# A change to a kernel

A Trainium2 kernel in raw Bass. Each change is traced through the code before it is run; then its result is given, and at the end why.

## The inputs

From the reference program:

~~~python
D_MODEL = 1024
BATCH = 1
SEQ = 256
DEPTH = 1
DEC_BATCH = 8
DEC_SEQ = 8
PAST_LEN = 2048
PAGE_SIZE = 128
MIX_WIDTH = D_MODEL
LRU_WIDTH = MIX_WIDTH // 2
SGU_WIDTH = MIX_WIDTH - LRU_WIDTH
HEAD_DIM = 64
LRU_HEADS = LRU_WIDTH // HEAD_DIM
SGU_HEADS = SGU_WIDTH // HEAD_DIM
N_OUT_GROUPS = MIX_WIDTH // HEAD_DIM
CHUNK = 128
CONV_WIDTH = 4
LRU_C = 8.0
IN_COLS = 2 * LRU_WIDTH + 2 * SGU_WIDTH
N_EXPERTS = 64
TOP_K = 8
EXPERT_DIM = D_MODEL // 4
SHARED_DIM = D_MODEL // 4
ROUTED_SCALE = 2.5
EPS = 1e-6
kernel_name = 'hymba_style_rglru_sgu_moe_adaln_step'
~~~

The reference program's inputs, by name, type and shape:

~~~text
x_prompt: float32 [1, 256, 1024]
x_sample: float32 [8, 8, 1024]
c_prompt: float32 [1, 1024]
c_sample: float32 [8, 1024]
state_lru_h: float32 [1, 8, 512]
state_conv: float32 [1, 8, 3, 512]
ada_w: float32 [1, 1024, 6144]
ada_b: float32 [1, 6144]
norm_mix_g: float32 [1, 1024]
norm_ffn_g: float32 [1, 1024]
w_in: float32 [1, 1024, 2048]
conv_w: float32 [1, 4, 512]
conv_b: float32 [1, 512]
gate_r_w: float32 [1, 8, 64, 64]
gate_r_b: float32 [1, 512]
gate_i_w: float32 [1, 8, 64, 64]
gate_i_b: float32 [1, 512]
lru_lambda: float32 [1, 512]
sgu_norm_g: float32 [1, 512]
sgu_w: float32 [1, 8, 128, 128]
sgu_b: float32 [1, 8, 128]
out_norm_g: float32 [1, 1024]
w_out: float32 [1, 1024, 1024]
router_w: float32 [1, 1024, 64]
router_bias: float32 [1, 64]
exp_w_gate: float32 [1, 64, 1024, 256]
exp_w_up: float32 [1, 64, 1024, 256]
exp_w_down: float32 [1, 64, 256, 1024]
shared_w_gate: float32 [1, 1024, 256]
shared_w_up: float32 [1, 1024, 256]
shared_w_down: float32 [1, 256, 1024]
final_norm_g: float32 [1024]
~~~

## The kernel

This version passes the check below. Parts that the changes do not touch are left out, as marked.

~~~python
from contextlib import ExitStack
import concourse.bass as bass
from concourse import mybir
F32 = mybir.dt.float32
U32 = mybir.dt.uint32
BF16 = mybir.dt.bfloat16
I32 = mybir.dt.int32
ALU = mybir.AluOpType
ACT = mybir.ActivationFunctionType
AX = mybir.AxisListType.X
P = 128
D = 1024
KT = D // P
NPR = 256
NB, NT = 8, 8
T = NPR + NB * NT
TILES = [(0, 128), (128, 128), (256, 64)]
W = 512
CW = 4
CT = W // P
NE = 64
FE = 256
NSEQ = 9
EPS = 1e-6
HALF = D // 2
OOB = 2 * D
SLOTS = 4
# ... lines 28 to 32 left out
def build(nc, io):
    with ExitStack() as ctx:
# ... lines 35 to 42 left out
        gu = [sb(f"gu{s}", [P, KT, 512]) for s in range(SLOTS)]
        dn = sb("dn", [P, SLOTS, 2 * D])
        x = sb("x", [P, 3, D])
        xn = sb("xn", [P, 3, D])
        xT = sb("xT", [P, KT, T])
        mb = sb("mb", [P, 2, 2, D])
        gmod = sb("gmod", [P, 2, D])
        gn = sb("gn", [P, D])
        sh = sb("sh", [P, 3, D])
        et = sb("et", [P, 7296])
        ident = sb("ident", [P, P])
        ones = sb("ones", [P, P])
# ... lines 55 to 59 left out
        chT = sb("chT", [P, CT, 41])
        small = sb("small", [P, 64])
        wrt = sb("wrt", [P, KT, NE])
# ... lines 63 to 69 left out
        hc = sb("hc", [P, CT, 36])
        dnf = dn[:, :, :].rearrange("p s n -> p (s n)")
        def lru(n):
            return dnf[:, n * 1280:(n + 1) * 1280].rearrange("p (c t) -> p c t", c=CT)
        xc, rr, aa, ii, dd, ga = (lru(n) for n in range(6))
# ... lines 75 to 94 left out
        hrow = shf[:, 2560:3072]
        xnf = xn[:, :, :].rearrange("p t n -> p (t n)")
        us = xnf[:, 0:1536].rearrange("p (t n) -> p t n", t=3)
# ... lines 98 to 103 left out
        up = part(512)
        hid_f = part(512)
        hid = hid_f.rearrange("p (s j f) -> p s j f", s=2, j=2)
# ... lines 107 to 116 stand in the diff
        mbf = mb[:, :, :, :].rearrange("p a b n -> p (a b n)")
        score = mbf[:, 0:192].rearrange("p (t e) -> p t e", t=3)
# ... lines 119 to 121 left out
        pos = mbf[:, 768:960].rearrange("p (t e) -> p t e", t=3)
# ... lines 123 to 126 left out
        rsc = mbf[:, 1408:1420]
# ... lines 128 to 138 stand in the diff
        ld_piece = [sem(f"ld_piece{i}") for i in range(SLOTS)]
        ld_gu = [sem(f"ld_gu{i}") for i in range(SLOTS)]
        ld_dn = [sem(f"ld_dn{i}") for i in range(SLOTS)]
        ld_shared_gu, ld_shared_dn = sem("ld_shared_gu"), sem("ld_shared_dn")
# ... lines 143 to 157 left out
        SH_NO = NP
        E_NO = NP + 1
        SH_SLOT = SH_NO % SLOTS
# ... lines 161 to 171 left out
        def dslot(u):
# ... lines 173 to 191 stand in the diff
        vrs = small[:, 9:12]
        s8 = small[:, 12:16]
# ... lines 194 to 198 left out
        def mb_view(w, g):
            return mb[0:P if w == 0 else 64, :, w, :].rearrange("p a (j g n) -> p a j g n", j=2, g=4)[:, :, :, g, :]
        def gmod_view(w, g):
            return gmod[0:P if w == 0 else 64, w, :].rearrange("p (j g n) -> p j g n", j=2, g=4)[:, :, g, :]
        def bc_view(b, n):
            return bank[b][0:n, :].rearrange("p (a j n) -> p a j n", a=2, j=2)
        block = ctx.enter_context(nc.Block())
        @block.sync
        def _(sync):
# ... lines 208 to 239 left out
            def load_dn(r, i, u):
# ... lines 241 to 245 left out
                sync.dma_start(dn[:, dslot(u), :], ed[i * U + u]).then_inc(ld_dn[dslot(u)], 16)
            def back(i, u):
# ... lines 248 to 254 stand in the diff
                load_dn(0, 0, u)
# ... lines 256 to 283 left out
            for t, (t0, n) in enumerate(TILES):
                sync.wait_ge(s["out_done"], t + 1)
                dst = io["y_prompt"][0, t0:t0 + n, :] if t < 2 else io["y_sample"].rearrange("b t n -> (b t) n")
# ... lines 287 to 291 left out
        def _(pool):
# ... lines 293 to 304 left out
            for g in range(4):
                pool.wait_ge(s["spreads"], 2 * g + 2)
                pool.affine_select(out=spread_p[:, :], in_=spread_p[:, :], compare_op=ALU.not_equal, fill=1.0, base=-32 * g,
                                   pattern=[[0, P]], channel_multiplier=1).then_inc(s["spreads"], 1)
# ... lines 309 to 314 stand in the diff
            pool.wait_ge(s["ld_wsn"], 16 * NB)
# ... lines 316 to 394 left out
        def _(act):
            nl = [0]
            def link(ins):
                nl[0] += 1
                ins.then_inc(act_link, 1)
# ... lines 400 to 410 stand in the diff
            act.wait_ge(s["sumsq_v"], 2)
            for t, (t0, n) in enumerate(TILES):
# ... lines 413 to 418 stand in the diff
            for r0, src in rows:
# ... lines 420 to 432 left out
            for b in range(NB):
# ... lines 434 to 443 stand in the diff
                return prj_bank((kind, n))
            act.wait_ge(s["conv_step"], 1)
# ... lines 446 to 472 left out
            def gelu(kind, dst):
                for t, (t0, n) in enumerate(TILES):
                    b = prj(kind, t)
                    if t < 2:
                        act.activation(dst[:, t, :], b[:, :], ACT.Gelu_apprx_tanh).then_inc(s["prj_evac"], 1)
                    else:
                        act.activation(dst[0:64, 2, 0:FE], b[0:64, 0:FE], ACT.Gelu_apprx_tanh).then_inc(s["gelu_half"], 1)
                        act.activation(dst[0:64, 2, FE:W], b[64:P, 0:FE], ACT.Gelu_apprx_tanh).then_inc(s["prj_evac"], 1)
            gelu("v", vv)
            act.wait_ge(s["gelu_half"], 1)
            for t, (t0, n) in enumerate(TILES):
                act.wait_ge(s["prj_evac"], prj_no[("v", t)] + 1)
                act.activation(us[0:n, t, :], vv[0:n, t, :], ACT.Square, accum_out=vss[0:n, t:t + 1]).then_inc(s["gv_sq"], 1)
            act.wait_ge(s["v_rs"], 4)
# ... lines 487 to 499 stand in the diff
            for t, (t0, n) in enumerate(TILES):
                if t == 2:
                    act.wait_ge(s["wout_ready"], 5)
                    act.activation(wo_hi, bank[WO_BANK[4]][64:P, :], ACT.Copy).then_inc(s["wo_moved"], 1)
                act.wait_ge(s["x2_done"], t + 1)
# ... lines 505 to 533 stand in the diff
            def gates(r, i, u):
                e = r * NE + i * U + u
                act.wait_ge(s["gu_done"], e + 1)
# ... lines 537 to 540 left out
            def y1(r, i, u):
                e = r * NE + i * U + u
                act.wait_ge(s["y_ready"], e + 1)
                act.wait_ge(s["idx_ready"], e + 1)
                if not (isinstance(e, int) and e < 2):
                    act.wait_ge(scattered[1], 16 * e - 16)
                act.activation(yo[:, u % 2, 1, :], bank[6][:, :], ACT.Copy, scale=pick_out[:, u, 1, 1:2]).then_inc(s["y1_evac"], 1)
# ... lines 548 to 553 stand in the diff
                        y1(r, i if u else i - 1, (u - 1) % U)
# ... lines 555 to 573 left out
        def _(pe):
            def tp_wait(n):
                if TP[n] >= 2:
                    pe.wait_ge(s["tp_evac"], TP[n] - 1)
                return tp_bank(n)
# ... lines 579 to 582 left out
            def ada(j):
                w = piece("ada", j)
                if j >= 2:
                    pe.wait_ge(s["mod_evac"], j - 1)
                for k in range(KT):
                    for g in range(4):
                        mm = pe.matmul(bank[j % 2][32 * g:32 * g + 32, 0:P], cT[:, k, :], w[:, k, g * P:(g + 1) * P],
                                       start=(k == 0), stop=(k == KT - 1))
                mm.then_inc(s["mod_ready"], 1)
# ... lines 592 to 596 left out
            def channels(kind, j):
                w = piece("in", j)
                for c in range(CT):
                    b = prj_wait(kind, c)
                    for k in range(KT):
                        mm = pe.matmul(b[:, 0:T], w[:, k, c * P:(c + 1) * P], xT[:, k, :], start=(k == 0), stop=(k == KT - 1))
                    mm.then_inc(s["prj_ready"], 1)
            def tile_product(b, t, w, width, ks=range(KT)):
                t0, n = TILES[t]
                for k in ks:
                    if t < 2:
                        mm = pe.matmul(b[:, 0:width], xT[:, k, t0:t0 + n], w[:, k, :], start=(k == 0), stop=(k == KT - 1))
                    else:
                        for c in range(2):
                            mm = pe.matmul(b[64 * c:64 * c + 64, 0:width // 2], xT[:, k, t0:t0 + n],
                                           w[:, k, c * width // 2:(c + 1) * width // 2], start=(k == 0), stop=(k == KT - 1))
                return mm
            def tokens(kind, j):
                w = piece("in", j)
                for t in range(3):
                    tile_product(prj_wait(kind, t), t, w, W).then_inc(s["prj_ready"], 1)
# ... lines 618 to 624 left out
            b = tp_wait("c")
            for k in range(KT):
# ... lines 627 to 637 stand in the diff
                        mm = pe.transpose(b[:, k * P:k * P + n], xn[0:n, t, (4 * h + k) * P:(4 * h + k + 1) * P], ident[0:n, 0:n])
# ... lines 639 to 660 stand in the diff
                for c in range(CT):
                    pe.matmul(prj_wait(kind, c)[:, 0:T], wt[:, c, :], xc[:, c, :], start=True, stop=True).then_inc(s["prj_ready"], 1)
# ... lines 663 to 673 left out
            for g in range(4):
                b = 4 + prj_no[("gm", g)] % 4
# ... lines 676 to 682 stand in the diff
            ada(9)
# ... lines 684 to 698 stand in the diff
                for g in range(8):
# ... lines 700 to 710 stand in the diff
                    b = bank[WO_BANK[2 * t + c]] if t < 2 else bank[WO_BANK[4]]
                    if t < 2:
                        for k in ks:
                            mm = pe.matmul(b[:, :], xT[:, k, t0:t0 + n], w[c][:, k, :], start=(k == 0), stop=(k == KT - 1))
                        if ks[-1] == KT - 1:
                            mm.then_inc(s["wout_ready"], 1)
                if t == 2:
                    for k in ks:
                        for c in range(2):
                            mm = pe.matmul(b[64 * c:64 * c + 64, :], xT[:, k, t0:t0 + n], w[c][:, k, :], start=(k == 0), stop=(k == KT - 1))
                    if ks[-1] == KT - 1:
                        mm.then_inc(s["wout_ready"], 1)
# ... lines 723 to 769 stand in the diff
# ... lines 770 to 773 left out
            for q in range(3):
# ... lines 775 to 809 stand in the diff
                    for t, (t0, n) in enumerate(TILES):
# ... lines 811 to 832 left out
            def gate_up(r, i, u, full):
                e = r * NE + i * U + u
                pe.wait_ge(ld_gu[gslot(u)], 8 * (e - u % SLOTS) + 32)
# ... lines 836 to 842 stand in the diff
# ... lines 843 to 850 left out
                blocks(0).then_inc(s["gu_done"], 1)
# ... lines 852 to 858 stand in the diff
                        mm = pe.transpose(bank[4][:, (2 * b + j) * 64:(2 * b + j + 1) * 64], hid[0:64, b, j, :], ident[0:64, 0:64])
# ... lines 860 to 863 left out
            def down(r, i, u, full):
# ... lines 865 to 871 stand in the diff
# ... lines 872 to 881 left out
            def body(r, i, first=False, last=False):
                now = is_full(r, i, 0)
# ... lines 884 to 889 stand in the diff
# ... lines 890 to 894 left out
                    if before is not None:
# ... lines 896 to 904 stand in the diff
# ... lines 905 to 915 left out
        def _(dve):
            nl = [0]
            def link(ins):
                nl[0] += 1
                ins.then_inc(dve_link, 1)
                dve.wait_ge(dve_link, nl[0])
            def tp_get(n):
                dve.wait_ge(s["tp_ready"], TP[n] + 1)
                return tp_bank(n)
# ... lines 925 to 948 left out
            dve.reciprocal(rstd, rstd).then_inc(s["rs_in"], 1)
            def mod(j):
# ... lines 951 to 958 stand in the diff
                dve.scalar_tensor_tensor(mb[0:64, 1, 1, :], mb[0:64, 1, 1, :], 1.0, gn[0:64, :], ALU.add, ALU.mult).then_inc(s["mod_scaled"], 1)
            def normed(t, done, work):
                n = TILES[t][1]
                w = t // 2
# ... lines 963 to 990 stand in the diff
# ... lines 991 to 1029 left out
            dve.tensor_copy(hc[:, :, 12:36].rearrange("p c (b j) -> p c b j", b=NB), xas[:, :, :, NT:SS]).then_inc(s["conv_done"], 1)
# ... lines 1031 to 1033 left out
                dve.tensor_copy(wT[:, 4 * h:4 * h + 4, :], tp_get(f"w{h}")[:, :].rearrange("p (g q) -> p g q", g=4)).then_inc(s["tp_evac"], 1)
# ... lines 1035 to 1064 left out
                dve.tensor_scalar(dd[:, c, :], tp_get(f"g{c}")[:, 0:T], EPS, None, ALU.add).then_inc(s["tp_evac"], 1)
# ... lines 1066 to 1080 left out
            link(dve.tensor_tensor(ga, ga, dd, ALU.mult))
# ... lines 1082 to 1090 stand in the diff
                sq = wnat[0:n, 0:4, :].rearrange("p g q -> p (g q)")
                bs = (bsT if t < 2 else bsS)[0:n, :].rearrange("p (g o) -> p g o", o=1).to_broadcast([n, 8, 64])
                st = 7 * t
                uu = us[0:n, t, :]
# ... lines 1095 to 1100 stand in the diff
                dve.wait_ge(s["yb_step"], st + 2)
                gs = small[0:n, 16:24]
                dve.tensor_reduce(gs, v3(sq), AX, ALU.add).then_inc(s["yb_step"], 1)
# ... lines 1104 to 1107 left out
                dve.wait_ge(s["yb_step"], st + 5)
# ... lines 1109 to 1124 stand in the diff
                for c in range(2):
# ... lines 1126 to 1137 left out
            def norm2(t):
# ... lines 1139 to 1146 left out
                normed(t, "xn_ready", work)
# ... lines 1148 to 1162 stand in the diff
                return ap.rearrange("p (t o) -> p t o", o=1).to_broadcast([P, 3, NE])
            dve.wait_ge(s["sc_done"], 3)
            dve.wait_ge(s["ld_router"], 32)
# ... lines 1166 to 1169 left out
            for t in range(3):
# ... lines 1171 to 1177 stand in the diff
            link(dve.reciprocal(rsc[:, 0:3], rsc[:, 0:3]))
# ... lines 1179 to 1195 left out
            link(dve.tensor_copy(cnt_i[:, NE:NE + 1], cmax))
# ... lines 1197 to 1211 stand in the diff
                    dve.wait_ge(s["sel_ready"], e)
                for t, (t0, n) in enumerate(TILES):
                    ins = dve.tensor_scalar(sel[0:n, t, :], iota_s[0:n, :], pos[0:n, t, bass.ds(i * U + u, 1)], None, ALU.is_equal)
# ... lines 1215 to 1224 left out
                dve.tensor_scalar(idx[:, u, :], pick_out[:, u, :, 0], halfc[:, 0:1], None, ALU.add).then_inc(s["idx_ready"], 1)
            def xt0(r, i, u):
                dve.wait_ge(s["xt_ready"], r * NE + i * U + u + 1)
                dve.tensor_copy(xt[:, 0].rearrange("p k h n -> p (k h n)"), bank[2][:, :]).then_inc(s["xt0_evac"], 1)
# ... lines 1229 to 1240 left out
            def y0(r, i, u):
# ... lines 1242 to 1260 left out
            def rounds(r):
# ... lines 1262 to 1269 stand in the diff
                    dve.wait_ge(s["sh_evac"], 6)
# ... lines 1271 to 1312 left out
def kernel(**inputs):
# ... lines 1314 to 1318 left out
    for name in _INS:
        a = np.ascontiguousarray(inputs[name])
        arrays[f"in_{name}"] = a
        io[name] = nc.dram_tensor(f"in_{name}", a.shape, mybir.dt.from_np(a.dtype), kind="ExternalInput").ap()
    for name, shape in _OUTS:
        io[name] = nc.dram_tensor(f"out_{name}", shape, F32, kind="ExternalOutput").ap()
# ... lines 1325 to 1327 left out
~~~

## The check

Each version is built for the chip and then run in the instruction-level simulator with its race detector on. The run must end, and the outputs must be finite and agree with the reference within bounds. A version can fail by a data race, a semaphore race, a deadlock, NaN or inf, wrong values, a read of memory that it has not written, or a refusal by the build. The simulator fills memory that was never written with NaN and refuses most reads of bytes that still belong to an earlier tile.

## Change 1, to the kernel above

~~~diff
--- before.py
+++ after.py
@@ -107,10 +107,11 @@
         hT = part(256).rearrange("p (s j n) -> p s j n", s=2, j=2)
         sel = part(384).bitcast(BF16).rearrange("p (t n) -> p t n", t=3)
         yo = part(2048).rearrange("p (a s n) -> p a s n", a=2, s=2)
+        xs_pre = dnf[0:64, 5120:5120 + D]
         shid = et[:, o[0] - 768:o[0] - 512]
         shT = et[:, o[0] - 512:o[0] - 256].rearrange("p (j n) -> p j n", j=2)
         sgs = et[:, o[0] - 256:o[0]]
-        up_s = up[0:64, 0:FE]
+        up_s = hid_f[0:64, 0:FE]
         wo_hi = hid_f[0:64, :]
         sqy = et[:, 3072:4096]
         assert o[0] <= 7296
@@ -128,11 +129,11 @@
         bank = [ctx.enter_context(nc.psum_tensor(f"bank{b}", [P, 512], F32)) for b in range(8)]
         names = """v_out consts consts_v cT_zero spreads blk_zero ld_c ld_x ld_ch ld_adab ld_gn ld_rg ld_sgu ld_wsn ld_rows ld_router
             acc_zeroed zero_ready csilu tp_ready tp_evac mod_ready mod_evac sumsq sumsq_v rs_in rstd_ready
-            bc_ready bc_evac_v bc_evac_a gm_in ffn_in gf_ready gf_in up_moved wo_moved mod_scaled xn_done xn_ready xn_free prj_ready prj_evac conv_step conv_done softp softp_exp
+            bc_ready bc_evac_v bc_evac_a gm_in ffn_in gf_ready gf_in up_moved wo_moved mod_scaled xn_done xn_done_s xn_ready xn_free prj_ready prj_evac conv_step conv_done softp softp_exp
             gates_done expd lru_den lru_sqrt lru_u lru_h ya_sq gms_eps gms_sqrt ya_done msk gv_sq v_rs v_sqrt v_done
             yb_step yb_sqrt out_small_ready out_small wout_ready x2_done x2_sq rs2_in rs2 sc_done route_step routed
             logit_done mask_done tok_written sh_ready sh_act sh_hid sh_down_ready sh_evac final_gn gf_back
-            xg_zero gelu_half sel_built sel_ready idx_ready gate_ready xt_ready xt0_evac xt1_evac gu_done sg_evac up_evac hid_ready
+            xg_zero h_ready h_evac x_pre pool_step gelu_half sel_built sel_ready idx_ready gate_ready xt_ready xt0_evac xt1_evac gu_done sg_evac up_evac hid_ready
             ht_ready ht_evac y_ready y0_evac y1_evac pool_go pad_set pos_shifted flags
             fin_step pre_done fin_sq fin_rs out_done gn_ffn gn_fin hc_done mix_free vq""".split()
         s = {n: sem(n) for n in names}
@@ -173,19 +174,19 @@
             return (1 + u) % SLOTS
         TP = {}
         for n in (["c"] + [f"x{t}{h}" for t in range(3) for h in range(2)] + ["ch", "w0", "w1", "ws"]
-                  + [f"g{c}" for c in range(CT)] + ["s0", "s1", "s2", "hc"] + ["y0", "y1", "y2"]
-                  + [f"z{t}{h}" for t in range(3) for h in range(2)] + ["logit", "pos"] + ["h0", "h1", "h2"]):
+                  + [f"g{c}" for c in range(CT)] + ["s0", "s1", "s2", "y0", "y1", "y2", "hc"]
+                  + [f"z{t}{h}" for t in range(3) for h in range(2)] + ["pos"]):
             TP[n] = len(TP)
         def tp_bank(n):
             return bank[2 + TP[n] % 2]
         PRJ = ([("xa", c) for c in range(CT)] + [("ga", c) for c in range(CT)] + [("r", c) for c in range(CT)]
                + [("i", c) for c in range(CT)] + [("gm", g) for g in range(4)] + [("v", t) for t in range(3)]
-               + [("u", t) for t in range(3)] + [("fp", g) for g in range(4)] + [("fs", g) for g in range(4)])
+               + [("fp", g) for g in range(4)] + [("fs", g) for g in range(4)] + [("u", t) for t in range(3)])
         prj_no = {n: i for i, n in enumerate(PRJ)}
         def prj_bank(n):
             return bank[4 + prj_no[n] % 4]
         WO_BANK = [4, 5, 6, 7, 0]
-        GF_BANK = [1, 7, 0, 6]
+        GF_BANK = [1, 5, 0, 6]
         rstd = small[:, 0:3]
         ssq = small[:, 3:6]
         vss = small[:, 6:9]
@@ -248,7 +249,7 @@
                 return (i, u - 1) if u else (i - 1, U - 1)
             for u in range(3):
                 load_gu(0, 0, u)
-            sync.wait_ge(s["ya_done"], 4 * CT)
+            sync.wait_ge(s["ya_done"], CT)
             sync.wait_ge(s["mix_free"], 1)
             sync.dma_start(dn[:, 0, :], io["shared_w_down"][0].rearrange("(p j) n -> p (j n)", j=2)).then_inc(ld_shared_dn, 16)
             for u in range(2):
@@ -309,6 +310,15 @@
                 ss = spread_s[:, :].rearrange("p (b t) -> p b t", b=NB)
                 pool.affine_select(out=ss, in_=ss, compare_op=ALU.not_equal, fill=1.0, base=-32 * g - 1,
                                    pattern=[[-1, NB], [0, NT]], channel_multiplier=1).then_inc(s["spreads"], 1)
+            pool.wait_ge(s["x_pre"], 3)
+            pool.wait_ge(s["bc_evac_a"], 4)
+            sc1 = mb[0:64, 1, 1, :]
+            pool.tensor_tensor(sc1, sc1, xs_pre, ALU.mult).then_inc(s["pool_step"], 1)
+            pool.wait_ge(s["pool_step"], 1)
+            pool.tensor_tensor(xs_pre, xs_pre, sc1, ALU.add).then_inc(s["pool_step"], 1)
+            pool.wait_ge(s["pool_step"], 2)
+            pool.tensor_tensor(xn[0:64, 2, :].rearrange("t (k p) -> t p k", k=KT), xs_pre.rearrange("t (p k) -> t p k", k=KT),
+                               mb[0:64, 0, 1, :].rearrange("t (p k) -> t p k", k=KT), ALU.add).then_inc(s["xn_done_s"], 1)
             pool.wait_ge(s["ld_sgu"], 16)
             pool.affine_select(out=wnat, in_=wnat, compare_op=ALU.is_ge, fill=0.0, base=0,
                                pattern=[[0, 8], [-1, P]], channel_multiplier=1).then_inc(s["msk"], 1)
@@ -400,11 +410,11 @@
                 act.wait_ge(act_link, nl[0])
             def bc_evac_act():
                 act.wait_ge(s["bc_ready"], 1)
+                for g in range(4):
+                    act.activation(mb_view(1, g), bc_view(g, 64), ACT.Copy).then_inc(s["bc_evac_a"], 1)
+                act.wait_ge(s["bc_ready"], 2)
                 for g in range(2):
                     act.activation(mb_view(0, g), bc_view(4 + g, P), ACT.Copy).then_inc(s["bc_evac_a"], 1)
-                act.wait_ge(s["bc_ready"], 2)
-                for g in range(2):
-                    act.activation(mb_view(1, g), bc_view(g, 64), ACT.Copy).then_inc(s["bc_evac_a"], 1)
             act.wait_ge(s["ld_c"], 32)
             act.activation(crow, crow, ACT.Silu).then_inc(s["csilu"], 1)
             act.wait_ge(s["ld_x"], 32)
@@ -413,6 +423,15 @@
                 act.activation(xn[0:n, t, :], x[0:n, t, :], ACT.Square, accum_out=ssq[0:n, t:t + 1]).then_inc(s["sumsq"], 1)
             act.wait_ge(s["rs_in"], 4)
             act.activation(rstd, rstd, ACT.Sqrt).then_inc(s["rstd_ready"], 1)
+            def xT_back(name, t):
+                t0, n = TILES[t]
+                for h in range(2):
+                    act.wait_ge(s["tp_ready"], TP[f"{name}{t}{h}"] + 1)
+                    act.activation(xT[:, 4 * h:4 * h + 4, t0:t0 + n],
+                                   tp_bank(f"{name}{t}{h}")[:, :].rearrange("p (k n) -> p k n", k=4)[:, :, 0:n], ACT.Copy).then_inc(s["tp_evac"], 1)
+            bc_evac_act()
+            for t in range(3):
+                xT_back("x", t)
             rows = [(0, io["state_conv"][0].rearrange("b j n -> (b j) n")), (24, io["state_lru_h"][0]), (32, io["conv_w"][0]),
                     (36, io["conv_b"]), (37, io["gate_r_b"]), (38, io["gate_i_b"]), (39, io["lru_lambda"]),
                     (40, io["out_norm_g"][:, 0:W])]
@@ -434,10 +453,9 @@
                 act.dma_start(bsS[8 * b:8 * b + 8, :], io["sgu_b"][0, :, 0:NT].rearrange("g p -> p g")).then_inc(s["ld_rows"], 16)
             act.dma_start(wrt[:, :, :], io["router_w"][0].rearrange("(p k) e -> p k e", k=KT)).then_inc(s["ld_router"], 16)
             act.dma_start(rbias[:, :], io["router_bias"].to_broadcast([P, NE])).then_inc(s["ld_router"], 16)
-            bc_evac_act()
             act.wait_ge(s["softp"], 2)
             act.activation(sp[1], sp[1], ACT.Exp, scale=-1.0).then_inc(s["softp_exp"], 1)
-            act.wait_ge(s["mod_scaled"], 2)
+            act.wait_ge(s["x_pre"], 3)
             act.dma_start(gn[:, :], io["norm_ffn_g"].to_broadcast([P, D])).then_inc(s["gn_ffn"], 16)
             def prj(kind, n):
                 act.wait_ge(s["prj_ready"], prj_no[(kind, n)] + 1)
@@ -487,13 +505,14 @@
             act.activation(vrs, vrs, ACT.Sqrt).then_inc(s["v_sqrt"], 1)
             act.wait_ge(s["gms_eps"], 5)
             act.activation(dd, dd, ACT.Sqrt).then_inc(s["gms_sqrt"], 1)
-            act.wait_ge(s["gv_sq"], 3)
-            gelu("u", us)
-            act.wait_ge(s["xn_done"], 3)
+            act.wait_ge(s["xn_done"], 2)
+            act.wait_ge(s["xn_done_s"], 1)
             for w, kind in enumerate(("fp", "fs")):
                 for g in range(4):
                     act.wait_ge(s["prj_ready"], prj_no[(kind, g)] + 1)
                     act.activation(mb_view(w, g), bc_view(4 + prj_no[(kind, g)] % 4, (P, 64)[w]), ACT.Copy).then_inc(s["prj_evac"], 1)
+            act.wait_ge(s["gv_sq"], 3)
+            gelu("u", us)
             for t, (t0, n) in enumerate(TILES):
                 act.wait_ge(s["yb_step"], 7 * t + 6)
                 act.activation(small[0:n, 16:24], small[0:n, 16:24], ACT.Sqrt).then_inc(s["yb_sqrt"], 1)
@@ -505,29 +524,33 @@
                 act.activation(sqy[0:n, :], x[0:n, t, :], ACT.Square, accum_out=ssq[0:n, t:t + 1]).then_inc(s["x2_sq"], 1)
                 act.wait_ge(s["rs2_in"], 2 * t + 2)
                 act.activation(rstd[0:n, t:t + 1], rstd[0:n, t:t + 1], ACT.Sqrt).then_inc(s["rs2"], 1)
+                if t:
+                    xT_back("z", t - 1)
             for g in range(4):
                 b = bc_view(GF_BANK[g], P)
                 act.wait_ge(s["gf_ready"], g + 1)
                 act.activation(gmod_view(0, g), b[:, 0], ACT.Copy).then_inc(s["gf_in"], 1)
                 act.activation(gmod_view(1, g), b[0:64, 1], ACT.Copy).then_inc(s["gf_in"], 1)
-            act.wait_ge(s["tp_ready"], TP["logit"] + 1)
+            xT_back("z", 2)
             act.wait_ge(s["pad_set"], 2)
-            for t, (t0, n) in enumerate(TILES):
-                act.activation(score[0:n, t, :], tp_bank("logit")[0:n, t * NE:(t + 1) * NE], ACT.Sigmoid).then_inc(s["sc_done"], 1)
+            act.wait_ge(s["logit_done"], 3)
+            for t, (t0, n) in enumerate(TILES):
+                act.activation(score[0:n, t, :], bank[7][0:n, t * NE:(t + 1) * NE], ACT.Sigmoid).then_inc(s["sc_done"], 1)
             for t, (t0, n) in enumerate(TILES):
                 act.wait_ge(s["sh_ready"], t + 1)
+                if t == 2:
+                    act.activation(up_s, bank[4 + t][64:P, 0:FE], ACT.Copy).then_inc(s["up_moved"], 1)
                 if t:
                     act.wait_ge(s["sh_hid"], t)
-                if t == 2:
-                    act.activation(up_s, bank[4 + t][64:P, 0:FE], ACT.Copy).then_inc(s["up_moved"], 1)
                 act.activation(sgs[0:n, :], bank[4 + t][0:n, 0:FE], ACT.Silu).then_inc(s["sh_act"], 1)
+            def shared_out(t):
+                n = TILES[t][1]
+                for c in range(2):
+                    act.wait_ge(s["sh_down_ready"], min(2 * t + c, 4) + 1)
+                    b = bank[5 + c][:, :] if t < 2 else bank[5][64 * c:64 * c + 64, :]
+                    act.activation(sh[0:n, t, c * HALF:(c + 1) * HALF], b, ACT.Copy).then_inc(s["sh_evac"], 1)
             act.wait_ge(s["out_small"], 64)
-            for t, (t0, n) in enumerate(TILES):
-                for c in range(2):
-                    q = min(2 * t + c, 4)
-                    b = bank[q % 2][64:P, :] if 2 * t + c == 5 else bank[q % 2][0:n, :]
-                    act.wait_ge(s["sh_down_ready"], q + 1)
-                    act.activation(sh[0:n, t, c * HALF:(c + 1) * HALF], b, ACT.Copy).then_inc(s["sh_evac"], 1)
+            shared_out(0)
             def xt1(r, i, u):
                 act.wait_ge(s["xt_ready"], r * NE + i * U + u + 1)
                 act.activation(xt[:, 1].rearrange("p k h n -> p (k h n)"), bank[3][:, :], ACT.Copy).then_inc(s["xt1_evac"], 1)
@@ -548,6 +571,9 @@
             def body(r, i, first=False, last=False):
                 for u in range(U):
                     gates(r, i, u)
+                    if first and u == 0 and r == 0:
+                        shared_out(1)
+                        shared_out(2)
                     if not (last and u == U - 1):
                         xt1(r, i + (u + 1) // U, (u + 1) % U)
                     if not (first and u == 0):
@@ -627,11 +653,19 @@
                 mm = pe.transpose(b[:, 32 * k:32 * k + NSEQ], crow[:, k::KT], ident[0:NSEQ, 0:NSEQ])
             mm.then_inc(s["tp_ready"], 1)
             pe.wait_ge(s["tp_evac"], 1)
+            def keep_warm(n, b=4):
+                for _ in range(n):
+                    pe.matmul(bank[b][:, 0:P], ones[:, :], ident[:, :], start=True, stop=True)
             for j in range(4):
                 ada(j)
+                if j in (1, 2):
+                    keep_warm(16 * j)
             def turn(name, done, t):
                 t0, n = TILES[t]
-                pe.wait_ge(s[done], t + 1)
+                if done == "xn_done" and t == 2:
+                    pe.wait_ge(s["xn_done_s"], 1)
+                else:
+                    pe.wait_ge(s[done], t + 1)
                 for h in range(2):
                     b = tp_wait(f"{name}{t}{h}")
                     for k in range(4):
@@ -639,22 +673,25 @@
                     mm.then_inc(s["tp_ready"], 1)
             pe.wait_ge(s["spreads"], 10)
             pe.wait_ge(s["mod_evac"], 4)
-            for w in range(2):
+            for w in (1, 0):
                 for g in range(4):
                     mm = spread(g if w else 4 + g, w, g, 0, 4)
                 mm.then_inc(s["bc_ready"], 1)
+            pe.wait_ge(s["bc_evac_a"], 4)
+            keep_warm(16, 0)
             for t in range(3):
                 turn("x", "xn_done", t)
+            pe.wait_ge(s["tp_evac"], TP["x21"] + 1)
+            channels("xa", 0)
             pe.wait_ge(s["ld_ch"], 16 * 8)
             b = tp_wait("ch")
             for c in range(CT):
                 mm = pe.transpose(b[:, 41 * c:41 * c + 41], chrow[0:41, c * P:(c + 1) * P], ident[0:41, 0:41])
             mm.then_inc(s["tp_ready"], 1)
-            pe.wait_ge(s["tp_evac"], TP["x21"] + 1)
-            channels("xa", 0)
             ada(4)
             ada(5)
             channels("ga", 1)
+            ada(6)
             pe.wait_ge(s["ld_rg"], 64)
             pe.wait_ge(s["conv_done"], 1)
             for kind, wt in (("r", wr), ("i", wi)):
@@ -676,7 +713,6 @@
                 prj_wait("gm", g)
                 spread(b, 0, g, 4, 6)
                 spread(b, 1, g, 4, 6, FE).then_inc(s["prj_ready"], 1)
-            ada(6)
             ada(7)
             tokens("v", 3)
             ada(8)
@@ -684,15 +720,16 @@
             pe.wait_ge(s["ya_sq"], 2)
             for c in range(CT):
                 pe.matmul(tp_wait(f"g{c}")[:, 0:T], blk[:, :], dd[:, c, :], start=True, stop=True).then_inc(s["tp_ready"], 1)
-            tokens("u", 2)
-            ada(10)
-            ada(11)
             def spread_ffn(w, kind):
                 for g in range(4):
                     prj_wait(kind, g)
                     spread(4 + prj_no[(kind, g)] % 4, w, g, 6, 10).then_inc(s["prj_ready"], 1)
             pe.wait_ge(s["mod_evac"], 10)
             spread_ffn(0, "fp")
+            spread_ffn(1, "fs")
+            tokens("u", 2)
+            ada(10)
+            ada(11)
             pe.wait_ge(s["v_done"], 3)
             for t, (t0, n) in enumerate(TILES):
                 b = tp_wait(f"s{t}")
@@ -700,11 +737,10 @@
                     w = wT[:, g, :] if t < 2 else wsT[0:64, g, :]
                     mm = pe.matmul(b[0:n, g * 64:(g + 1) * 64], w, vv[0:n, t, g * 64:(g + 1) * 64], start=True, stop=True)
                 mm.then_inc(s["tp_ready"], 1)
-            spread_ffn(1, "fs")
             w = [piece("out", 0), piece("out", 1)]
             pe.wait_ge(s["prj_evac"], len(PRJ))
             pe.wait_ge(s["mod_evac"], 12)
-            pe.wait_ge(s["ya_done"], 4 * CT)
+            pe.wait_ge(s["ya_done"], CT)
             def wout(t, ks):
                 t0, n = TILES[t]
                 for c in range(2):
@@ -723,47 +759,54 @@
             for t in range(3):
                 wout(t, range(4))
             pe.wait_ge(s["lru_h"], 2)
-            b = tp_wait("hc")
-            for c in range(CT):
-                mm = pe.transpose(b[0:36, c * P:(c + 1) * P], hc[:, c, :], ident[:, :])
-            mm.then_inc(s["tp_ready"], 1)
-            for t, (t0, n) in enumerate(TILES):
+            def turn_y(t):
+                n = TILES[t][1]
                 pe.wait_ge(s["yb_step"], 7 * t + 7)
                 b = tp_wait(f"y{t}")
                 for k in range(4):
                     mm = pe.transpose(b[:, k * P:k * P + n], us[0:n, t, k * P:(k + 1) * P], ident[0:n, 0:n])
                 mm.then_inc(s["tp_ready"], 1)
-            for t in range(3):
-                pe.wait_ge(s["tp_evac"], TP[f"y{t}"] + 1)
-                wout(t, range(4, KT))
+            turn_y(0)
+            turn_y(1)
+            pe.wait_ge(s["tp_evac"], TP["y0"] + 1)
+            wout(0, range(4, KT))
+            turn_y(2)
+            pe.wait_ge(s["tp_evac"], TP["y1"] + 1)
+            wout(1, range(4, KT))
+            b = tp_wait("hc")
+            for c in range(CT):
+                mm = pe.transpose(b[0:36, c * P:(c + 1) * P], hc[:, c, :], ident[:, :])
+            mm.then_inc(s["tp_ready"], 1)
+            pe.wait_ge(s["tp_evac"], TP["y2"] + 1)
+            wout(2, range(4, KT))
             def shared_gu(t):
                 tile_product(bank[4 + t], t, gu[SH_SLOT], 2 * FE).then_inc(s["sh_ready"], 1)
             def logits(t):
                 t0, n = TILES[t]
-                b = tp_bank("logit")
                 for k in range(KT):
-                    mm = pe.matmul(b[0:n, t * NE:(t + 1) * NE], xT[:, k, t0:t0 + n], wrt[:, k, :], start=(k == 0), stop=(k == KT - 1))
-                return mm
+                    mm = pe.matmul(bank[7][0:n, t * NE:(t + 1) * NE], xT[:, k, t0:t0 + n], wrt[:, k, :], start=(k == 0), stop=(k == KT - 1))
+                mm.then_inc(s["logit_done"], 1)
             turn("z", "xn_ready", 0)
             pe.wait_ge(s["tp_evac"], TP["z01"] + 1)
             pe.wait_ge(ld_shared_gu, 32)
+            pe.wait_ge(s["ld_router"], 32)
+            logits(0)
             shared_gu(0)
             turn("z", "xn_ready", 1)
             pe.wait_ge(s["x2_done"], 3)
             pe.wait_ge(s["mod_evac"], 12)
+            for c in range(2, 4):
+                pe.matmul(bank[1][:, c * P:(c + 1) * P], ident[:, :], ident[:, :], start=True, stop=True)
             for g in range(4):
                 spread(GF_BANK[g], 0, g, 10, 12)
                 spread(GF_BANK[g], 1, g, 10, 12, FE).then_inc(s["gf_ready"], 1)
+            pe.wait_ge(s["tp_evac"], TP["z11"] + 1)
+            logits(1)
             turn("z", "xn_ready", 2)
             pe.wait_ge(s["tp_evac"], TP["z21"] + 1)
-            pe.wait_ge(s["ld_router"], 32)
-            tp_wait("logit")
-            for t in range(3):
-                mm = logits(t)
-            mm.then_inc(s["tp_ready"], 1)
-            shared_gu(1)
+            logits(2)
             pe.wait_ge(s["gf_in"], 8)
-            shared_gu(2)
+            tile_product(bank[5], 1, gu[SH_SLOT], 2 * FE, range(4))
             pe.wait_ge(s["mask_done"], 1)
             b = tp_wait("pos")
             for t, (t0, n) in enumerate(TILES):
@@ -775,35 +818,12 @@
                 m = TILES[q][1]
                 mm = pe.matmul(b[:, 3 * NE:4 * NE], ones[0:m, :], mask[0:m, q, :], start=(q == 0), stop=(q == 2))
             mm.then_inc(s["tp_ready"], 1)
-            for t, (t0, n) in enumerate(TILES):
-                pe.wait_ge(s["sh_hid"], t + 1)
-                b = tp_wait(f"h{t}")
-                for j in range(2):
-                    mm = pe.transpose(b[:, j * P:j * P + n], shid[0:n, j * P:(j + 1) * P], ident[0:n, 0:n])
-                mm.then_inc(s["tp_ready"], 1)
-                pe.wait_ge(s["tp_evac"], TP[f"h{t}"] + 1)
-                if t == 0:
-                    pe.wait_ge(ld_shared_dn, 16)
-                if t:
-                    pe.wait_ge(s["sh_evac"], 2 * t - 1)
-                if t == 2:
-                    for j in range(2):
-                        for c in range(2):
-                            mm = pe.matmul(bank[0][64 * c:64 * c + 64, :], shT[:, j, 0:n],
-                                           dn[:, 0, j * D + c * HALF:j * D + (c + 1) * HALF], start=(j == 0), stop=(j == 1))
-                    mm.then_inc(s["sh_down_ready"], 1)
-                for c in range(2 if t < 2 else 0):
-                    if t == 1 and c == 1:
-                        pe.wait_ge(s["sh_evac"], 2)
-                    for j in range(2):
-                        mm = pe.matmul(bank[c][:, :], shT[:, j, 0:n],
-                                       dn[:, 0, j * D + c * HALF:j * D + (c + 1) * HALF], start=(j == 0), stop=(j == 1))
-                    mm.then_inc(s["sh_down_ready"], 1)
+            tile_product(bank[5], 1, gu[SH_SLOT], 2 * FE, range(4, KT)).then_inc(s["sh_ready"], 1)
             def pick(r, i, u):
                 e = r * NE + i * U + u
                 pe.wait_ge(s["sel_built"], e + 1)
                 if isinstance(e, int) and e == 0:
-                    pe.wait_ge(s["sh_hid"], 3)
+                    pe.wait_ge(s["sc_done"], 3)
                 else:
                     pe.wait_ge(s["gate_ready"], e)
                 for b in range(2):
@@ -836,7 +856,7 @@
                 pe.wait_ge(s["xt0_evac"], e + 1)
                 pe.wait_ge(s["xt1_evac"], e + 1)
                 if isinstance(e, int) and e < 2:
-                    pe.wait_ge(s["sh_evac"], 6)
+                    pe.wait_ge(s["gf_in"], 8)
                 else:
                     pe.wait_ge(s["up_evac"], e - 1)
                 w = gu[gslot(u)]
@@ -852,7 +872,9 @@
             def turn_h(r, i, u, full):
                 e = r * NE + i * U + u
                 pe.wait_ge(s["hid_ready"], e + 1)
-                if not (isinstance(e, int) and e == 0):
+                if isinstance(e, int) and e == 0:
+                    pe.wait_ge(s["h_evac"], 3)
+                else:
                     pe.wait_ge(s["ht_evac"], e)
                 def half(b):
                     for j in range(2):
@@ -865,7 +887,9 @@
                 e = r * NE + i * U + u
                 pe.wait_ge(ld_dn[dslot(u)], 4 * (e - u % SLOTS) + 16)
                 pe.wait_ge(s["ht_evac"], e + 1)
-                if not (isinstance(e, int) and e == 0):
+                if isinstance(e, int) and e == 0:
+                    pe.wait_ge(s["sh_evac"], 6)
+                else:
                     pe.wait_ge(s["y0_evac"], e)
                     pe.wait_ge(s["y1_evac"], e)
                 def blocks(b):
@@ -884,6 +908,9 @@
                 before = None if first else is_full(r, i - 1, U - 1)
                 for u in range(U):
                     gate_up(r, i, u, now)
+                    if first and u == 0 and r == 0:
+                        shared_down(1)
+                        shared_down(2)
                     if before is not None:
                         turn_h(r, i if u else i - 1, (u - 1) % U, before)
                     if not (last and u >= U - 2):
@@ -896,9 +923,41 @@
                         down(r, i if u else i - 1, (u - 1) % U, before)
                     before, now = now, after
                 return before
+            def shared_down(t):
+                t0, n = TILES[t]
+                pe.wait_ge(s["sh_hid"], t + 1)
+                if t:
+                    pe.wait_ge(s["h_evac"], t)
+                for j in range(2):
+                    mm = pe.transpose(bank[4][:, j * P:j * P + n], shid[0:n, j * P:(j + 1) * P], ident[0:n, 0:n])
+                mm.then_inc(s["h_ready"], 1)
+                if t == 0:
+                    pe.wait_ge(ld_shared_dn, 16)
+                    pe.wait_ge(s["sh_hid"], 2)
+                    pe.wait_ge(s["sh_act"], 3)
+                else:
+                    pe.wait_ge(s["sh_evac"], 2 * t)
+                pe.wait_ge(s["h_evac"], t + 1)
+                def product(c, j):
+                    dst = bank[5 + c][:, :] if t < 2 else bank[5][64 * c:64 * c + 64, :]
+                    return pe.matmul(dst, shT[:, j, 0:n], dn[:, 0, j * D + c * HALF:j * D + (c + 1) * HALF],
+                                     start=(j == 0), stop=(j == 1))
+                if t < 2:
+                    for c in range(2):
+                        product(c, 0)
+                        product(c, 1).then_inc(s["sh_down_ready"], 1)
+                else:
+                    for j in range(2):
+                        product(0, j)
+                        mm = product(1, j)
+                    mm.then_inc(s["sh_down_ready"], 1)
             def rounds(r):
                 pick(r, 0, 0)
+                if r == 0:
+                    shared_gu(2)
                 pick(r, 0, 1)
+                if r == 0:
+                    shared_down(0)
                 turn_x(r, 0, 0, is_full(r, 0, 0))
                 body(r, 0, first=True)
                 with pe.Fori(1, NE // U - 1) as i:
@@ -951,8 +1010,15 @@
                 dve.wait_ge(s["mod_ready"], j + 1)
                 dve.tensor_tensor(mods[:, j, :], bank[j % 2][:, 0:P], adab[:, j, :], ALU.add).then_inc(s["mod_evac"], 1)
             dve.wait_ge(s["ld_adab"], 64)
-            for j in range(4):
+            for j in range(3):
                 mod(j)
+            work = dnf[:, 2560:2560 + 2 * D]
+            dve.wait_ge(s["rstd_ready"], 1)
+            dve.wait_ge(s["ld_gn"], 16)
+            for t, (t0, n) in enumerate(TILES):
+                dst = work[:, t * D:(t + 1) * D] if t < 2 else xs_pre
+                dve.scalar_tensor_tensor(dst, x[0:n, t, :], rstd[0:n, t:t + 1], gn[0:n, :], ALU.mult, ALU.mult).then_inc(s["x_pre"], 1)
+            mod(3)
             def scales(sm_gn, gn_count):
                 dve.wait_ge(s[sm_gn], gn_count)
                 dve.scalar_tensor_tensor(mb[:, 1, 0, :], mb[:, 1, 0, :], 1.0, gn[:, :], ALU.add, ALU.mult).then_inc(s["mod_scaled"], 1)
@@ -963,28 +1029,16 @@
                 link(dve.scalar_tensor_tensor(work[0:n, :], x[0:n, t, :], rstd[0:n, t:t + 1], mb[0:n, 1, w, :], ALU.mult, ALU.mult))
                 dve.tensor_tensor(xn[0:n, t, :].rearrange("t (k p) -> t p k", k=KT), work[0:n, :].rearrange("t (p k) -> t p k", k=KT),
                                   mb[0:n, 0, w, :].rearrange("t (p k) -> t p k", k=KT), ALU.add).then_inc(s[done], 1)
-            dve.wait_ge(s["bc_ready"], 1)
-            for g in range(2, 4):
-                link(dve.tensor_copy(mb_view(0, g), bc_view(4 + g, P)))
             dve.wait_ge(s["bc_ready"], 2)
             for g in range(2, 4):
-                link(dve.tensor_copy(mb_view(1, g), bc_view(g, 64)))
-            dve.wait_ge(s["bc_evac_a"], 4)
-            scales("ld_gn", 16)
-            dve.wait_ge(s["rstd_ready"], 1)
-            dve.wait_ge(s["mod_scaled"], 2)
-            work = dnf[:, 5120:5120 + D]
-            for t in range(3):
-                normed(t, "xn_done", work)
-                if t < 2:
-                    dve.wait_ge(s["xn_done"], t + 1)
-            def xT_get(name, t):
-                t0, n = TILES[t]
-                for h in range(2):
-                    dve.tensor_copy(xT[:, 4 * h:4 * h + 4, t0:t0 + n],
-                                    tp_get(f"{name}{t}{h}")[:, :].rearrange("p (k n) -> p k n", k=4)[:, :, 0:n]).then_inc(s["tp_evac"], 1)
-            for t in range(3):
-                xT_get("x", t)
+                dve.tensor_copy(mb_view(0, g), bc_view(4 + g, P)).then_inc(s["bc_evac_v"], 1)
+            dve.wait_ge(s["bc_evac_v"], 2)
+            dve.wait_ge(s["bc_evac_a"], 6)
+            for t in range(2):
+                w = work[:, t * D:(t + 1) * D]
+                link(dve.scalar_tensor_tensor(w, mb[:, 1, 0, :], 1.0, w, ALU.add, ALU.mult))
+                dve.tensor_tensor(xn[:, t, :].rearrange("t (k p) -> t p k", k=KT), w.rearrange("t (p k) -> t p k", k=KT),
+                                  mb[:, 0, 0, :].rearrange("t (p k) -> t p k", k=KT), ALU.add).then_inc(s["xn_done"], 1)
             dve.wait_ge(s["tp_evac"], TP["x21"] + 1)
             dve.memset(small[:, 60:61], 0.0).then_inc(s["xn_free"], 1)
             dve.tensor_copy(chT[:, :, :], tp_get("ch")[:, 0:41 * CT].rearrange("p (c r) -> p c r", c=CT)).then_inc(s["tp_evac"], 1)
@@ -1082,9 +1136,10 @@
             mod(10)
             mod(11)
             for c in range(CT):
-                for _ in range(4):
-                    ins = dve.tensor_scalar(xT[:, c, _ * 80:(_ + 1) * 80], ga[:, c, _ * 80:(_ + 1) * 80], chT[:, c, 40:41], None, ALU.mult)
-                    ins.then_inc(s["ya_done"], 1)
+                dve.tensor_scalar(xT[:, c, :], ga[:, c, :], chT[:, c, 40:41], None, ALU.mult).then_inc(s["ya_done"], 1)
+            def y_back(t):
+                t0, n = TILES[t]
+                dve.tensor_copy(xT[:, 4:8, t0:t0 + n], tp_get(f"y{t}")[:, :].rearrange("p (k n) -> p k n", k=4)[:, :, 0:n]).then_inc(s["tp_evac"], 1)
             for t, (t0, n) in enumerate(TILES):
                 def v3(ap):
                     return ap.rearrange("p (g d) -> p g d", g=8)
@@ -1095,6 +1150,8 @@
                 dve.tensor_tensor(v3(sq), v3(tp_get(f"s{t}")[0:n, :]), bs, ALU.add).then_inc(s["tp_evac"], 1)
                 dve.wait_ge(s["tp_evac"], TP[f"s{t}"] + 1)
                 dve.wait_ge(s["prj_evac"], prj_no[("u", t)] + 1)
+                if t == 2:
+                    dve.wait_ge(s["gelu_half"], 2)
                 dve.tensor_tensor(uu, uu, sq, ALU.mult).then_inc(s["yb_step"], 1)
                 dve.wait_ge(s["yb_step"], st + 1)
                 dve.tensor_tensor(sq, uu, uu, ALU.mult).then_inc(s["yb_step"], 1)
@@ -1109,16 +1166,13 @@
                 dve.reciprocal(gs, gs).then_inc(s["yb_step"], 1)
                 dve.wait_ge(s["yb_sqrt"], t + 1)
                 dve.tensor_tensor(v3(uu), v3(uu), gs.rearrange("p (g o) -> p g o", o=1).to_broadcast([n, 8, 64]), ALU.mult).then_inc(s["yb_step"], 1)
-            dve.tensor_copy(hrow[0:36, :], tp_get("hc")[0:36, :]).then_inc(s["tp_evac"], 1)
-            dve.wait_ge(s["tp_evac"], TP["hc"] + 1)
-            dve.memset(small[:, 62:63], 0.0).then_inc(s["hc_done"], 1)
-            for t, (t0, n) in enumerate(TILES):
-                dve.tensor_copy(xT[:, 4:8, t0:t0 + n], tp_get(f"y{t}")[:, :].rearrange("p (k n) -> p k n", k=4)[:, :, 0:n]).then_inc(s["tp_evac"], 1)
+            for t in range(3):
+                y_back(t)
             dve.memset(small[:, 63:64], 0.0).then_inc(s["mix_free"], 1)
             dve.wait_ge(s["gm_in"], 4)
             dve.wait_ge(s["prj_evac"], len(PRJ))
             scales("gn_ffn", 16)
-            dve.wait_ge(s["mod_scaled"], 4)
+            dve.wait_ge(s["mod_scaled"], 2)
             work = et[:, 4096 + HALF:4096 + HALF + D]
             def residual(t):
                 n = TILES[t][1]
@@ -1148,15 +1202,15 @@
                 dve.wait_ge(s["xn_ready"], t + 1)
             residual(0)
             norm2(0)
+            dve.tensor_copy(hrow[0:36, :], tp_get("hc")[0:36, :]).then_inc(s["tp_evac"], 1)
+            dve.wait_ge(s["tp_evac"], TP["hc"] + 1)
+            dve.memset(small[:, 62:63], 0.0).then_inc(s["hc_done"], 1)
             residual(1)
             dve.wait_ge(s["x2_done"], 2)
-            xT_get("z", 0)
             norm2(1)
             residual(2)
             dve.wait_ge(s["x2_done"], 3)
-            xT_get("z", 1)
             norm2(2)
-            xT_get("z", 2)
             dve.memset(score[64:P, 2, :], 0.5).then_inc(s["pad_set"], 1)
             dve.memset(pos[64:P, 2, :], 0.0).then_inc(s["pad_set"], 1)
             def over_e(ap):
@@ -1171,7 +1225,6 @@
                 dve.match_replace(rest[:, t, :], top[:, t, :], biased[:, t, :], -3.0e38).then_inc(s["route_step"], 1)
             dve.wait_ge(s["route_step"], 6)
             dve.tensor_scalar(mask, rest, -3.0e38, None, ALU.is_equal).then_inc(s["mask_done"], 1)
-            dve.memset(small[:, 59:60], 0.0).then_inc(s["tp_evac"], 1)
             dve.wait_ge(s["mask_done"], 1)
             link(dve.tensor_tensor(score, score, mask, ALU.mult))
             link(dve.tensor_reduce(rsc[:, 0:3], score, AX, ALU.add))
@@ -1197,15 +1250,21 @@
             dve.tensor_copy(cnt_i[:, 0:NE], b[:, 3 * NE:4 * NE]).then_inc(s["tp_evac"], 1)
             dve.wait_ge(s["tp_evac"], TP["pos"] + 1)
             dve.memset(small[:, 58:59], 0.0).then_inc(s["flags"], 1)
-            for t, (t0, n) in enumerate(TILES):
+            def shared_hidden(t):
+                n = TILES[t][1]
                 dve.wait_ge(s["sh_act"], t + 1)
                 if t == 2:
                     dve.wait_ge(s["up_moved"], 1)
                 if t:
-                    dve.wait_ge(s["tp_ready"], TP[f"h{t - 1}"] + 1)
+                    dve.wait_ge(s["h_ready"], t)
                 dve.tensor_tensor(shid[0:n, :].rearrange("t (j p) -> t p j", j=2), sgs[0:n, :].rearrange("t (p j) -> t p j", j=2),
                                   (bank[4 + t][0:n, FE:2 * FE] if t < 2 else up_s).rearrange("t (p j) -> t p j", j=2), ALU.mult).then_inc(s["sh_hid"], 1)
-                dve.tensor_copy(shT[:, :, 0:n], tp_get(f"h{t}")[:, 0:2 * P].rearrange("p (j n) -> p j n", j=2)[:, :, 0:n]).then_inc(s["tp_evac"], 1)
+            def shared_turned(t):
+                n = TILES[t][1]
+                dve.wait_ge(s["h_ready"], t + 1)
+                if t:
+                    dve.wait_ge(s["sh_down_ready"], 2 * t)
+                dve.tensor_copy(shT[:, :, 0:n], bank[4][:, 0:2 * P].rearrange("p (j n) -> p j n", j=2)[:, :, 0:n]).then_inc(s["h_evac"], 1)
             def select(r, i, u):
                 e = r * NE + i * U + u
                 if not (isinstance(e, int) and e == 0):
@@ -1262,8 +1321,17 @@
                 select(r, 0, 0)
                 index(r, 0, 0)
                 select(r, 0, 1)
+                if r == 0:
+                    shared_hidden(0)
                 index(r, 0, 1)
+                if r == 0:
+                    shared_turned(0)
+                    shared_hidden(1)
                 xt0(r, 0, 0)
+                if r == 0:
+                    shared_turned(1)
+                    shared_hidden(2)
+                    shared_turned(2)
                 body(r, 0, first=True)
                 if r == 0:
                     dve.wait_ge(s["gf_in"], 8)
~~~

### Trace

1. Hunks in order.
- Views: adds `xs_pre` (dnf columns 5120 to 6143, 64 rows); `up_s` moves from `up` to `hid_f`.
- Names: adds `xn_done_s`, `h_ready`, `h_evac`, `x_pre`, `pool_step`.
- TP drops `logit` and h0 to h2 and puts `hc` after `y2`; PRJ puts `u` last; `GF_BANK[1]` goes 7 to 5.
- Sync: `ya_done` threshold becomes CT.
- Pool: three tensor_tensor ops build the sample xn.
- ACT: w=1 bc evacuations first, xT evacuations (`xT_back`), ffn evacuations before `gelu("u")`, logits from bank 7, `shared_out`.
- PE: `keep_warm`, w order (1, 0), earlier `ada(6)`, u after fs, y before hc, shared expert spread into round 0 on banks 4, 5, 6.
- DVE: `x_pre`, new normalisation, one ya op per c, `y_back`, hc after norm2(0), `shared_hidden` and `shared_turned`.

2. First normalisation. DVE writes x·rstd·gn into dnf 2560:4608 (tiles 0, 1) and `xs_pre` (tile 2). Pool waits `x_pre` 3 and `bc_evac_a` 4; ACT's first four increments are exactly `mb_view(1, g)`, g=0..3, so every byte of mb[0:64, :, 1] exists. Pool's chain waits `pool_step` 1 and 2. The result is xs + xs·sc + shift, equal to (1+sc)·xs + shift. All Pool operands are SBUF. DVE tiles 0 and 1 wait `bc_evac_v` 2 and `bc_evac_a` 6, which cover g=0..3 of w=0. Values agree with the old form.

3. Do the scratch bytes collide? The lru views step by 1280: aa 2560, ii 3840, dd 5120. They are produced from projections that follow the xa channels, and PE issues those after `tp_evac` 7, itself after `xn_done` 2 and `xn_done_s`. Other aliases in lines 75 to 94 are left out. gn is reloaded after `x_pre` 3, its last early read.

4. Banks at the start. w=1 goes to banks 0..3 after `mod_evac` 4 and `tp_evac` 1; w=0 to 4..7. `pe.wait_ge(s["bc_evac_a"], 4)` precedes `keep_warm(16, 0)` and the x transposes in banks 2 and 3. xa in 4..7 waits `tp_evac` 7: ACT read banks 4 and 5 before `xT_back`, and DVE read 6 and 7 before `xn_done`. `keep_warm` reads `ones` and `ident`; the fill of `ones` and PE's consts wait are left out.

5. Can ACT deadlock by evacuating before its row DMAs? x needs ld_x, ld_gn, ld_adab; the printed ACT loads after the move are ld_ch rows, bsS and the router. Where ld_adab and ld_gn are issued is left out. PE now needs ld_ch only after xa, past ACT's x evacuations, so that part has no cycle.

6. `ada(6)` before r/i waits `mod_evac` 5, so DVE's `mod(4)` must precede any wait on r/i; its position is left out. Consumption order of the pieces stays xa, 4, 5, ga, 6, 7, v, 8, 9, u, 10, 11, so slots agree.

7. PRJ numbers: v 20..22, fp 23..26, fs 27..30, u 31..33. ACT evacuates v, fp, fs, u in that order. mb overwrites wait `xn_done` 2 and `xn_done_s` 1. `gelu("u")` waits `gv_sq` 3 before overwriting us. PE wants `mod_evac` 10 before u; the printed DVE waits on u come after mod(11). DVE waits 32, 33, 34 for u. `len(PRJ)` is still 34.

8. TP numbers: s 15..17, y 18..20, hc 21, z 22..27, pos 28. Two engines now increment `tp_evac`. Could z01 (bank 3, wait 22) be let through by ACT's z00 evacuation instead of hc's? ACT reaches `xT_back("z", 0)` only after `x2_done` 2, from residual(1), and DVE waits `tp_evac` 22 after the hc copy before residual(1). So the 22nd increment is always hc's. hc itself waits 20 (y1, bank 3). pos waits 27, z20's evacuation of bank 2. The dummy increment went with `logit`.

9. y path: DVE finishes all yb steps without PE turn_y, then y_back. PE waits 19, 20, 21 before the upper halves of `wout`. The open accumulations in banks 4..7 and 0 meet no other write there, so their start bits stay.

10. Residual cycle? ACT t=1 needs z0 turned; PE turns z0 on `xn_ready` 1 and the hc evacuation, both ahead of residual(1). ACT then reaches t=2 and gives `wo_moved`; residual(2) follows; PE's `x2_done` 3 wait is met. No loop.

11. Bank 7 logits: logits(0) waits `tp_evac` 24, after `x2_done` 2, so residual(1) has read bank 7. Each t finishes its group before the next start; a start clears bits, not data, as the Trainium skill's PSUM page says. GF banks 1, 5, 0, 6 are free after `x2_done` 3 and `mod_evac` 12. ACT reads bank 7 after `logit_done` 3, and pick waits `sc_done` 3.

12. Shared expert, t=0. PE pick 0, shared_gu(2) in bank 6 (after `gf_in` 8), pick 1, shared_down(0): `sh_hid` 1 frees bank 4. DVE copies shT on `h_ready` 1, then shared_hidden(1) gives `sh_hid` 2, and ACT gives `sh_act` 3. The products in banks 5 and 6 follow both, plus `h_evac` 1. `up_moved` precedes `sh_act` 3, so bank 6 is fully read.

13. t=1: gate_up(0) needs xt0, which DVE issues before shared_turned(1). PE transposes on `h_evac` 1; DVE waits `sh_down_ready` 2, copies, then shared_hidden(2) gives `sh_hid` 3. PE waits `sh_evac` 2. ACT, after gates(0), drains 3 and 4. t=2: transpose, `sh_evac` 4, `h_evac` 3 (DVE needs `sh_down_ready` 4), products at partitions 0 and 64 of bank 5, count 5, `sh_evac` 6. The halves use separate quadrants, so their starts do not clear each other. No cycle.

14. Afterwards turn_h(0) waits `h_evac` 3 for bank 4, down(0) waits `sh_evac` 6 for banks 5 and 6. Gate/up waits `gf_in` 8; its banks are left out. shT and sgs lie in the last yo part (u=1), written only after a y_ready that follows shared_down(2). `up_s` in hid_f is read on DVE before its body. wo_hi was read before `x2_done` 3. Totals of `sh_ready` (3), `sh_down_ready` (5) and `sh_evac` (6) are unchanged.

15. ya: CT increments, both printed waits say CT. `mod_scaled` now totals 2 and the printed wait says 2. Left-out waits on either cannot be checked.

16. No fault follows from the printed lines. The riskiest new access is z01 into bank 3 beside hc's evacuation, closed by ACT's `x2_done` wait together with DVE's `tp_evac` wait after the hc copy. Residual risk lies in left-out lines: aliases of dnf 2560:4608, `mod(4)`'s place, the fill of `ones`, and the issuers of ld_adab and ld_gn. The forecast is a pass.

Verdict before the run: it passes the check (chance of passing: 75 in 100).

### Result

The version passed the check.

## Why change 1 passed

A near version failed with a data race:

~~~text
PsumBankConflict: PSUM bank conflict (core 0): PE WRITE(bank3) and the earlier DVE READ(bank3) both use PSUM bank 3, partitions 0-31, and nothing orders them: the earlier instruction is DVE instruction #151 and engine PE is only synchronized with DVE instructions through #150.
Prior Instruction I-15229 : DVE TensorTensor wait:S[tp_ready]>=18 out=[dt.float32@et_set+1388:[[7296, 64], [1, 512]]] in=[dt.float32@bank3_set:[[512, 64], [1, 512]], dt.float32@et_set+7028:[[7296, 64], [1, 8], [0, 64]]] op=AluOpType.add  update:S[tp_evac]++1
[cut]
~~~

From that version to this one:

~~~diff
--- before.py
+++ after.py
@@ -796,4 +796,6 @@
             pe.wait_ge(s["x2_done"], 3)
             pe.wait_ge(s["mod_evac"], 12)
+            for c in range(2, 4):
+                pe.matmul(bank[1][:, c * P:(c + 1) * P], ident[:, :], ident[:, :], start=True, stop=True)
             for g in range(4):
                 spread(GF_BANK[g], 0, g, 10, 12)
@@ -1149,4 +1151,6 @@
                 dve.wait_ge(s["tp_evac"], TP[f"s{t}"] + 1)
                 dve.wait_ge(s["prj_evac"], prj_no[("u", t)] + 1)
+                if t == 2:
+                    dve.wait_ge(s["gelu_half"], 2)
                 dve.tensor_tensor(uu, uu, sq, ALU.mult).then_inc(s["yb_step"], 1)
                 dve.wait_ge(s["yb_step"], st + 1)
@@ -1163,7 +1167,6 @@
                 dve.wait_ge(s["yb_sqrt"], t + 1)
                 dve.tensor_tensor(v3(uu), v3(uu), gs.rearrange("p (g o) -> p g o", o=1).to_broadcast([n, 8, 64]), ALU.mult).then_inc(s["yb_step"], 1)
-                if t:
-                    y_back(t - 1)
-            y_back(2)
+            for t in range(3):
+                y_back(t)
             dve.memset(small[:, 63:64], 0.0).then_inc(s["mix_free"], 1)
             dve.wait_ge(s["gm_in"], 4)
~~~

The count `tp_evac` says how many evacuations finished, not which. In this change it is most exposed where the s and y turns alternate banks 2 and 3. `s2` has `TP` 17 and `y1` has 19, so both use bank 3, and `tp_wait("y1")` waits for 18. That is safe only if the 18th increment is the `s2` read.

Here DVE reads s0, s1 and s2 (increments 16, 17, 18) inside the loop, and only afterwards runs `for t in range(3): y_back(t)`, giving 19 to 21.

The near version called `y_back(t - 1)` inside the loop. At t=1 it evacuated y0 before s2 was read, so y0 gave 18 and s2 gave 19. PE could pass the wait and transpose y1 into bank 3 during the s2 read. The message fits: the DVE TensorTensor waits `S[tp_ready]>=18`, reads bank 3, updates `tp_evac`, and is #151 while PE is synchronised only through #150, likely y0's copy. The PE write is not named in full; it is likely y1's transpose.

The rule comes from the code's count and the message. The Trainium skill's PSUM page says a TensorE write and a VectorE read on one bank and quadrant at once collide.

The trace in hindsight. The forecast was right. Steps 8 and 9 come nearest: step 8 asks which increment meets a `tp_evac` wait, but only for z01, hc and pos. Step 9 notes that "DVE finishes all yb steps without PE turn_y, then y_back", the very order that matters, yet never ties it to y1's wait of 18 and the s2 read in bank 3. Step 16 therefore ranks z01 as the riskiest access and misses y1. Steps 3, 4, 5, 6, 14 and 15 leaned on left-out lines: aliases, the fill of `ones`, the DMA issuers, the place of `mod(4)`, the gate/up banks, other waits. The pass settles those doubts for the simulator only; a chip was not run.

To carry over. When evacuations share one counter over alternating banks, and a change reorders either the producers or the consumers, list the consumer's increments in program order and check that each `tp_wait` count is reached only by the read of that same bank.
